# A change to a kernel

A Trainium2 kernel in Tile for eight cores. Each change is traced through the code before it is run; then its result is given, and at the end why.

## The inputs

From the reference program:

~~~python
D_MODEL = 1024
BATCH = 1
SEQ = 512
DEPTH = 2
CHUNK = 64
N_MIXERS = 2
MIX_WIDTH = D_MODEL // 2
SGU_CHUNK = 128
SGU_HEADS = 4
SGU_HEAD_DIM = MIX_WIDTH // SGU_HEADS
CONV_WIDTH = 3
N_MEM = 256
XA_HEADS = 4
XA_HEAD_DIM = MIX_WIDTH // XA_HEADS
N_EXPERTS = 16
N_GROUPS = 4
GROUP_SIZE = N_EXPERTS // N_GROUPS
TOP_K = 2
D_EXPERT = D_MODEL // 2
N_A = (DEPTH + 1) // 2
N_B = DEPTH // 2
ALPHA = (2 * DEPTH) ** 0.25
BETA = (8 * DEPTH) ** -0.25
LN_EPS = 1e-5
kernel_name = "hybrid_gmlp_shortconv_memxattn_grouped_moe"
_drawn_inputs = setup_float32
def setup_float32(seed: int = 0) -> dict:
    key = jax.random.key(0)
    ks = jax.random.split(key, 20)
    d = D_MODEL
    def nrm(k, shape, scale):
        return jax.random.normal(k, shape, jnp.float32) * scale
    x = nrm(ks[0], (BATCH, SEQ, d), 1.0)
    mem = nrm(ks[1], (BATCH, N_MEM, d), 1.0)
    w_in_a = nrm(ks[2], (N_A, d, 3 * MIX_WIDTH), d ** -0.5)
    sgu_ln_g = 1.0 + nrm(ks[3], (N_A, MIX_WIDTH), 0.02)
    sgu_ln_b = nrm(ks[4], (N_A, MIX_WIDTH), 0.02)
    sgu_w = nrm(ks[5], (N_A, SGU_HEADS, SGU_CHUNK, SGU_CHUNK), SGU_CHUNK ** -0.5)
    sgu_b = 1.0 + nrm(ks[6], (N_A, SGU_HEADS, SGU_CHUNK), 0.02)
    w_in_b = nrm(ks[7], (N_B, d, 4 * MIX_WIDTH), d ** -0.5)
    conv_w = nrm(ks[8], (N_B, CONV_WIDTH, MIX_WIDTH), CONV_WIDTH ** -0.5)
    kv_scale = jnp.concatenate([jnp.ones((MIX_WIDTH,), jnp.float32),
                                jnp.full((MIX_WIDTH,), BETA, jnp.float32)]) * (d ** -0.5)
    w_kv = nrm(ks[9], (DEPTH, d, 2 * MIX_WIDTH), 1.0) * kv_scale
    w_out = nrm(ks[10], (DEPTH, 2 * MIX_WIDTH, d), BETA * (2 * MIX_WIDTH) ** -0.5)
    ln1_g = 1.0 + nrm(ks[11], (DEPTH, d), 0.02)
    ln1_b = nrm(ks[12], (DEPTH, d), 0.02)
    router_w = nrm(ks[13], (d, N_EXPERTS), d ** -0.5)
    router_b = nrm(ks[14], (N_EXPERTS,), 0.01)
    w_gate = nrm(ks[15], (DEPTH, N_EXPERTS, d, D_EXPERT), d ** -0.5)
    w_up = nrm(ks[16], (DEPTH, N_EXPERTS, d, D_EXPERT), d ** -0.5)
    w_down = nrm(ks[17], (DEPTH, N_EXPERTS, D_EXPERT, d), BETA * D_EXPERT ** -0.5)
    ln2_g = 1.0 + nrm(ks[18], (DEPTH, d), 0.02)
    ln2_b = nrm(ks[19], (DEPTH, d), 0.02)
    return {"x": x, "mem": mem, "w_in_a": w_in_a, "sgu_ln_g": sgu_ln_g, "sgu_ln_b": sgu_ln_b,
            "sgu_w": sgu_w, "sgu_b": sgu_b, "w_in_b": w_in_b, "conv_w": conv_w,
            "w_kv": w_kv, "w_out": w_out, "ln1_g": ln1_g, "ln1_b": ln1_b,
            "router_w": router_w, "router_b": router_b, "w_gate": w_gate, "w_up": w_up,
            "w_down": w_down, "ln2_g": ln2_g, "ln2_b": ln2_b}
def setup_float32(seed=0):
    import zlib
    import numpy as np
    out = dict(_drawn_inputs(seed))
    spreads = {}
    factors = {'sgu_ln_g': 6.394, 'sgu_ln_b': 3.727, 'sgu_b': 5.247}
    for name, (base, spread) in spreads.items():
        noise = np.random.default_rng([zlib.crc32(name.encode()), seed]).standard_normal(out[name].shape)
        drawn = base * np.exp(spread * noise) if base else spread * noise
        out[name] = __import__('jax').numpy.asarray(drawn.astype(out[name].dtype))
    for name, factor in factors.items():
        out[name] = (out[name] * factor).astype(out[name].dtype)
    return out
def setup_inputs():
    return {k: jnp.asarray(v).astype(jnp.bfloat16) for k, v in setup_float32(0).items()}
~~~

## The kernel

This version passes the check below. Parts that the changes do not touch are left out, as marked.

~~~python
from contextlib import ExitStack
from concourse import mybir
import concourse.bass as bass
from concourse.masks import make_identity
BF = mybir.dt.bfloat16
F32 = mybir.dt.float32
I32 = mybir.dt.int32
SLOTS = 64
ALU = mybir.AluOpType
ACT = mybir.ActivationFunctionType
AX = mybir.AxisListType
ENG = mybir.EngineType
ALL = ("core_a", "core_b", "hbm")
G = [list(range(8))]
ALPHA = 4 ** 0.25
EPS = 1e-5
SCALE = 128 ** -0.5
def input_shard_spec():
    return {
        "x": (None, ("core_a", "core_b"), None),
        "w_kv": (None, None, ALL),
        "sgu_w": (None, None, "hbm", None),
        "sgu_b": (None, None, "hbm"),
        "w_gate": (None, ALL, None, None),
        "w_up": (None, ALL, None, None),
        "w_down": (None, ALL, None, None),
    }
def kernel(tc, ins, outs):
    nc = tc.nc
    out = outs[0]
    SYNC = mybir.DependencyInfo(mybir.DependencyClass.Sync, mybir.DependencyReason.DATA)
    with ExitStack() as st:
# ... lines 33 to 38 left out
        def ps(shape, dt, name):
            return pp.tile(shape, dt, tag="ps", name=name)
# ... lines 41 to 44 left out
        def load(o, i, **kw):
            d = nc.sync.dma_start(out=o, in_=i, **kw)
            if gate[0] is not None:
                tc.add_manual_dep(d.ins, gate[0], SYNC, reason="keep the queues clear for a collective")
                gate[0] = None
            return d
        def gate_on(trigger):
            gate[0] = trigger.ins.name
        early1 = sp.tile([128, 4096], BF, tag="cs", name="early1")
        early2 = sp.tile([128, 4096], BF, tag="rc", name="early2")
        xc32 = sp.tile([128, 1024], F32, tag="xall", name="xc32")
# ... lines 56 to 60 left out
        win0 = wp.tile([128, 8, 1536], BF, tag="win", name="win0")
        wina = ins["w_in_a"][0].rearrange("(k p) c -> p k c", p=128)
        wkvs = [ins["w_kv"][l].rearrange("(k p) c -> p k c", p=128) for l in range(2)]
        prow = sp.tile([9, 1024], BF, name="prow")
# ... lines 65 to 71 left out
        sgw = sp.tile([64, 4, 128], BF, name="sgw")
        load(sgw[:], ins["sgu_w"][0].rearrange("h i j -> i h j"))
        sgb = sp.tile([1, 4, 64], BF, name="sgb")
# ... lines 75 to 78 left out
        def load_wout(l):
            wout[l] = wp.tile([128, 8, 1024], BF, tag="wout", name=f"wout{l}")
            src = ins["w_out"][l].rearrange("(k p) c -> p k c", p=128)
            load(wout[l][:, 0:4], src[:, 0:4])
            load(wout[l][:, 4:8], src[:, 4:8])
        def load_w(dst, key, l, e, k0=0, k1=8):
            if (l, e) not in dst:
                dst[l, e] = wp.tile([128, 8, 512], BF, tag=f"w{key}{e}", name=f"w{key}{l}{e}")
            src = ins["w_gate" if key == "g" else "w_up"][l, e].rearrange("(k p) f -> p k f", p=128)
            load(dst[l, e][:, k0:k1], src[:, k0:k1])
        def load_d(l, e):
            wd[l, e] = wp.tile([128, 4, 1024], BF, tag=f"wd{e}", name=f"wd{l}{e}")
            load(wd[l, e][:], ins["w_down"][l, e].rearrange("(k p) f -> p k f", p=128))
        identf = cp.tile([128, 128], F32, name="identf")
        make_identity(nc, identf[:])
        ident = cp.tile([128, 128], BF, name="ident")
        nc.vector.tensor_copy(ident[:], identf[:])
        ones = cp.tile([128, 128], BF, name="ones")
        nc.gpsimd.memset(ones[:], 1.0)
        onesf = cp.tile([128, 64], F32, name="onesf")
        nc.gpsimd.memset(onesf[:], 1.0)
        scr = cp.tile([1, 1], F32, name="scr")
        nc.scalar.activation(scr[:], onesf[0:1, 0:1], ACT.Gelu)
        cneg = cp.tile([1, 8], BF, name="cneg")
        nc.gpsimd.memset(cneg[:], -1024.0)
        mhalf = cp.tile([128, 1], F32, name="mhalf")
        nc.gpsimd.memset(mhalf[:], -0.5)
        tri = cp.tile([128, 128], BF, name="tri")
        nc.gpsimd.affine_select(out=tri[:], in_=ones[:], compare_op=ALU.is_gt, fill=0.0,
                                base=0, pattern=[[1, 128]], channel_multiplier=-1)
        iota = cp.tile([128, 128], BF, name="iota")
# ... lines 110 to 112 left out
        selT = cp.tile([128, 4, 64], BF, name="selT")
        base16 = cp.tile([128, 16], F32, name="base16")
# ... lines 115 to 118 left out
        pairA = cp.tile([128, 128], F32, name="pairA")
        pairD = cp.tile([128, 128], F32, name="pairD")
        hI = cp.tile([128, 128], F32, name="hI")
# ... lines 122 to 125 left out
        flags = cp.tile([128, 2], F32, name="flags")
        nc.gpsimd.memset(flags[:], 1.0)
        nc.gpsimd.memset(flags[64:128, 0:1], 0.0)
        hflag = cp.tile([128, 8], F32, name="hflag")
# ... lines 130 to 133 left out
        hf = cp.tile([128, 1], F32, name="hf")
        nc.vector.tensor_copy(hf[:], flags[:, bass.ds(half_v, 1)])
        hmask = cp.tile([128, 1], F32, name="hmask")
        nc.vector.tensor_copy(hmask[:], hflag[:, bass.ds(pid_v, 1)])
        hsel = cp.tile([128, 64], F32, name="hsel")
        alphaI = cp.tile([128, 128], F32, name="alphaI")
        nc.vector.tensor_scalar(alphaI[:], identf[:], ALPHA, None, ALU.mult)
        nc.vector.tensor_copy(hsel[:], alphaI[:, bass.ds(half_v * 64, 64)])
        E = cp.tile([9, 9, 64], BF, name="E")
        nc.gpsimd.tensor_copy(E[:], ident[0:9, 0:9].unsqueeze(2).broadcast_to([9, 9, 64]))
        epsc = cp.tile([128, 3], F32, name="epsc")
        nc.gpsimd.memset(epsc[:], 0.0)
        nc.gpsimd.memset(epsc[:, 1:2], EPS)
        pwarm = pw_.tile([128, 512], F32, name="pwarm")
        def warm(n, dep=None):
            if dep is not None:
                p, w = dep.shape
                nc.tensor.matmul(pwarm[0:w, 0:16], lhsT=dep, rhs=onesf[0:p, 0:16], start=True, stop=True)
            for _ in range(n):
                nc.tensor.matmul(pwarm[:], lhsT=ident[:], rhs=ident[:].unsqueeze(1).broadcast_to([128, 4, 128]),
                                 start=True, stop=True)
        prm = sp.tile([32, 128], BF, name="prm")
        nc.gpsimd.dma_start(out=prm[0:16, :], in_=ins["ln1_g"][:, :].rearrange("l (k f) -> (l k) f", f=128))
        nc.gpsimd.dma_start(out=prm[16:32, :], in_=ins["ln1_b"][:, :].rearrange("l (k f) -> (l k) f", f=128))
        rwb = sp.tile([128, 8, 16], BF, name="rwb")
        nc.gpsimd.dma_start(out=rwb[:], in_=ins["router_w"][:, :].rearrange("(k p) e -> p k e", p=128))
        rbb = sp.tile([64, 16], BF, name="rbb")
        nc.gpsimd.dma_start(out=rbb[:], in_=ins["router_b"][:].unsqueeze(0).broadcast_to([64, 16]))
        cw12 = sp.tile([12, 128], BF, name="cw12")
        nc.gpsimd.dma_start(out=cw12[:], in_=ins["conv_w"][0].rearrange("w (c p) -> (w c) p", p=128))
        def copy(i, o, in_):
            if i % 2 == 0:
                return nc.vector.tensor_copy(o, in_)
            return nc.scalar.copy(o, in_)
        kva, vv = {}, {}
        kvs = sp.tile([128, 2, 256], BF, name="kvs")
        def preload(fn):
            nc.scalar.activation(scr[:], onesf[0:1, 0:1], fn)
        def kv_mm(l):
            pkv = ps([128, 256], F32, "pkv")
            for k in range(8):
                mm = nc.tensor.matmul(pkv[:], lhsT=wkv[:, l, k, :], rhs=memT[:, k, :], start=k == 0, stop=k == 7)
            (nc.scalar.copy if l else nc.vector.tensor_copy)(kvs[:, l, :], pkv[:])
            return mm
        def kv_send(l, cc, r):
            return cc.remote_dma_broadcast_einops(kva[l][:], kvs[:, l, :], remote_sem=r, repeat="R p f -> S p R f")
        def make_v(l):
            vv[l] = sp.tile([128, 2, 512], BF, name=f"vv{l}")
            for mt in range(2):
                pt = ps([128, 512], BF, "pv")
                for h in range(4):
                    nc.tensor.transpose(pt[:, h * 128:(h + 1) * 128], kva[l][:, 4 + h, mt * 128:(mt + 1) * 128], ident[:])
                copy(mt if l == 0 else 1, vv[l][:, mt, :], pt[:])
        def score_mm(l, qT):
            pss = ps([128, 2, 256], F32, "pss")
            for hp in range(2):
                for par in range(2):
                    h = 2 * hp + par
                    nc.tensor.matmul(pss[par * 64:par * 64 + 64, hp, :], lhsT=qT[:, h, :], rhs=kva[l][:, h, :],
                                     start=True, stop=True)
            nmx = sp.tile([128, 2], F32, tag="nmx", name="nmx")
            nc.vector.tensor_reduce(nmx[:], pss[:], axis=AX.X, op=ALU.max, negate=True)
            return pss, nmx
        def score_exp(pss, nmx):
            p_ = sp.tile([128, 2, 256], F32, tag="p_", name="p_")
            sm = sp.tile([128, 2], F32, tag="sm", name="sm")
            for hp in range(2):
                nc.scalar.activation(p_[:, hp, :], pss[:, hp, :], ACT.Exp, bias=nmx[:, hp:hp + 1],
                                     accum_out=sm[:, hp:hp + 1])
            return p_, sm
        def softmax_norm(p_, sm):
            rs = sp.tile([128, 2], F32, tag="rs", name="rs")
            nc.vector.reciprocal(rs[:], sm[:])
            pb = sp.tile([128, 2, 256], BF, tag="pb", name="pb")
            nc.vector.tensor_scalar(pb[:, 0, :], p_[:, 0, :], rs[:, 0:1], None, ALU.mult)
            nc.scalar.activation(pb[:, 1, :], p_[:, 1, :], ACT.Copy, scale=rs[:, 1:2])
            return pb
        def attend_T(pb):
            ppT = ps([128, 4, 128], BF, "ppT")
            for hp in range(2):
                for mt in range(2):
                    nc.tensor.transpose(ppT[:, hp * 2 + mt, :], pb[:, hp, mt * 128:(mt + 1) * 128], ident[:])
            pT = sp.tile([128, 4, 128], BF, tag="pT", name="pT")
            nc.vector.tensor_copy(pT[:], ppT[:])
            return pT
        def attend_V(l, pT):
            xaT = sp.tile([128, 4, 64], BF, tag="xaT", name=f"xaT{l}")
            px = ps([128, 4, 64], F32, "px")
            for h in range(4):
                hp, par = h // 2, h % 2
                for mt in range(2):
                    nc.tensor.matmul(px[:, h, :], lhsT=vv[l][:, mt, h * 128:(h + 1) * 128],
                                     rhs=pT[:, hp * 2 + mt, par * 64:par * 64 + 64], start=mt == 0, stop=mt == 1)
            nc.scalar.copy(xaT[:], px[:])
            return xaT
        lnp = {}
        COL = ((0, 256), (256, 384), (384, 512))
        def ln_row(i, key):
            pr_ = ps([128, 512], F32, f"plr{i}")
            for h in range(2):
                nc.tensor.matmul(pr_[64 * h:64 * h + 64, :], lhsT=E[:, i, :], rhs=prow[:, 512 * h:512 * h + 512],
                                 start=True, stop=True)
            lnp[key] = sp.tile([128, 512], BF, name=f"{key[0]}_{key[1]}")
            nc.scalar.copy(lnp[key][:], pr_[:])
        def ln_stats(pos_):
            n = len(pos_)
            stt = sp.tile([128, n, 6], F32, tag="stt", name="stt")
            for c, po in enumerate(pos_):
                nc.vector.bn_stats(stt[:, c, :], po[:])
            mv = sp.tile([128, 2], F32, tag="mv", name="mv")
            nc.vector.bn_aggr(mv[:], stt[:].rearrange("p n s -> p (n s)"))
            return mv
        def ln_pst(mv):
            pst = ps([128, 4], F32, "pst")
            nc.tensor.matmul(pst[:, 0:2], lhsT=pairA[:], rhs=mv[:], start=True, stop=True)
            nc.tensor.matmul(pst[:, 2:3], lhsT=pairD[:], rhs=mv[:, 0:1], start=True, stop=True)
            return pst
        def ln_finish(pos_, pst, g):
            ms = sp.tile([128, 3], F32, tag="ms", name="ms")
            nc.vector.tensor_tensor(ms[:], pst[:, 0:3], epsc[:], ALU.add)
            rstd = sp.tile([128, 1], F32, tag="rstd", name="rstd")
            nc.vector.scalar_tensor_tensor(rstd[:], ms[:, 2:3], ms[:, 2:3], ms[:, 1:2], ALU.mult, ALU.add)
            nc.gpsimd.tensor_tensor(rstd[:], rstd[:], mhalf[:], ALU.pow)
            t_ = sp.tile([128, 512], F32, tag="t_", name="t_")
            for c, po in enumerate(pos_):
                sl = slice(*COL[c]) if len(pos_) > 1 else slice(0, 512)
                nc.vector.scalar_tensor_tensor(t_[:, sl], po[:], ms[:, 0:1], g[:, sl], ALU.subtract, ALU.mult)
            return t_, ms, rstd
        def out_mm(l, po, c, src, k, stop=False):
            for h in range(2):
                nc.tensor.matmul(po[c][64 * h:64 * h + 64, :], lhsT=src,
                                 rhs=wout[l][:, k, 512 * h + COL[c][0]:512 * h + COL[c][1]], start=False, stop=stop)
        def mixer_tail(l, po, xaT, loads, mid=None):
            for c in range(3):
                for k in range(4):
                    out_mm(l, po, c, xaT[:, k, :], 4 + k, k == 3)
            mv = ln_stats(po)
            r_ = sp.tile([128, 512], F32, tag="r_", name="r_")
            for c in range(3):
                nc.scalar.copy(r_[:, COL[c][0]:COL[c][1]], po[c][:])
            warm(2)
            pst = ln_pst(mv)
            rT = sp.tile([128, 4, 128], F32, tag="rT", name="rT")
            for c in range(3):
                k0, k1 = COL[c][0] // 128, COL[c][1] // 128
                prT = ps([128, k1 - k0, 128], F32, f"prT{c}")
                for kk in range(k0, k1):
                    nc.tensor.transpose(prT[:, kk - k0, :], r_[:, kk * 128:(kk + 1) * 128], identf[:])
                nc.scalar.copy(rT[:, k0:k1, :], prT[:])
            t_, ms, rstd = ln_finish(po, pst, lnp["ln1_g", l])
            warm(1)
            pl = ps([64, 16], F32, "pl")
            for kk in range(4):
                for h in range(2):
                    nc.tensor.matmul(pl[:], lhsT=rT[:, kk, 64 * h:64 * h + 64], rhs=gbW[:, l, 4 * h + kk, 0:16],
                                     start=h + kk == 0, stop=h + kk == 4)
            x1b = sp.tile([128, 512], BF, tag="x1b", name=f"x1b{l}")
            xall = sp.tile([128, 2, 8, 256], BF, tag="xall", name=f"xall{l}")
            call = sp.tile([128, 4, 17], F32, tag="call", name=f"call{l}")
            comb = sp.tile([64, 17], F32, tag="comb", name=f"comb{l}")
            if l == 0:
                kva[1] = sp.tile([128, 8, 256], BF, name="kva1")
            with tc.collective(replica_groups=G, shared_outs=[xall[:], call[:]] + ([kva[1][:]] if l == 0 else []),
                               sems=4 - l) as cc:
                incs = []
                for c in range(2):
                    sl = slice(256 * c, 256 * c + 256)
                    nc.scalar.activation(x1b[:, sl], t_[:, sl], ACT.Copy, scale=rstd[:])
                    incs.append(cc.remote_dma_broadcast_einops(
                        xall[:, c], x1b[:, sl], remote_sem=cc.sems[c],
                        repeat="R (t p) f -> S (R p) t f", sizes={"t": 8}))
                rb_ = cc.sems[2]
                sc = sp.tile([64, 16], F32, tag="sc", name="sc")
                nc.vector.scalar_tensor_tensor(sc[:], cb[:, l, 0:16], ms[0:64, 0:1], pl[:], ALU.mult, ALU.subtract)
                nc.vector.scalar_tensor_tensor(sc[:], sc[:], rstd[0:64, :], cb[:, l, 16:32], ALU.mult, ALU.subtract)
                nc.scalar.activation(sc[:], sc[:], ACT.Exp)
                preload(ACT.Silu)
                nc.vector.tensor_scalar(sc[:], sc[:], 1.0, None, ALU.add)
                nc.vector.reciprocal(sc[:], sc[:])
                sel = sp.tile([64, 4, 4], F32, tag="sel", name="sel")
                self_ = sel[:].rearrange("p a b -> p (a b)")
                nc.vector.tensor_tensor(self_, sc[:], rbs[:], ALU.add)
                pr = sp.tile([64, 4, 6], F32, tag="pr", name="pr")
                nc.vector.tensor_tensor(pr[:, :, 0:3], sel[:, :, 0:3], sel[:, :, 1:4], ALU.add)
                nc.vector.tensor_tensor(pr[:, :, 3:5], sel[:, :, 0:2], sel[:, :, 2:4], ALU.add)
                nc.vector.tensor_tensor(pr[:, :, 5:6], sel[:, :, 0:1], sel[:, :, 3:4], ALU.add)
                gs = sp.tile([64, 4], F32, tag="gs", name="gs")
                nc.vector.tensor_reduce(gs[:], pr[:], axis=AX.X, op=ALU.max)
                gm = sp.tile([64, 1], F32, tag="gm", name="gm")
# ... lines 323 to 325 left out
                top = sp.tile([64, 8], F32, tag="top", name="top")
# ... lines 327 to 333 left out
                else:
                    warm(4)
                    warm(3, sc[:])
                    warm(2, gs[:])
                inc2 = cc.remote_dma_broadcast_einops(call[:], comb[:], remote_sem=rb_,
                                                      repeat="R (t p) f -> S (R p) t f", sizes={"t": 4})
                if l == 0:
                    inc3 = kv_send(1, cc, cc.sems[3])
                gate_on(cbi)
                loads()
                for c in range(2):
                    cc.wait_inc(cc.sems[c], incs[c], acquire=[xall[:, c]])
                cc.wait_inc(rb_, inc2, acquire=[call[:]])
                if l == 0:
                    cc.wait_inc(cc.sems[3], inc3, acquire=[kva[1][:]])
            warm(2, comb[:, 0:16])
            return t_, rstd, xall, call
        def extra_pass(l, pos, xall, cmb, cs):
            D = sp.tile([128, 4, 2, 128], BF, tag="D", name="Dx")
            for t in range(4):
                for e in range(2):
                    nc.vector.tensor_scalar(D[:, t, e, :], iota[:], pos[:, t, e:e + 1], None, ALU.is_equal)
            xeT = sp.tile([128, 8, 256], BF, tag="xeT", name="xeTx")
            for d in range(8):
                h, kk = d // 4, d % 4
                pg = ps([128, 256], F32, "pgx")
                for t in range(4):
                    nc.tensor.matmul(pg[:], lhsT=xall[:, kk // 2, 4 * h + t, (kk % 2) * 128:(kk % 2 + 1) * 128],
                                     rhs=D[:, t, :, :].rearrange("p e s -> p (e s)"), start=t == 0, stop=t == 3)
                nc.vector.tensor_scalar(xeT[:, d, :], pg[:], gbT[:, 1, l, d:d + 1], None, ALU.add)
            y = sp.tile([128, 2, 1024], BF, tag="y", name="yx")
            S = sp.tile([128, 8, 128], BF, tag="S", name="Sx")
            ws = sp.tile([128, 2], F32, tag="ws", name="wsx")
            for e in range(2):
                pgt = ps([128, 4, 128], F32, "pgtx")
                put = ps([128, 4, 128], F32, "putx")
                for w, pt in ((wg[l, e], pgt), (wu[l, e], put)):
                    for f in range(4):
                        for k in range(8):
                            nc.tensor.matmul(pt[:, f, :], lhsT=w[:, k, f * 128:(f + 1) * 128],
                                             rhs=xeT[:, k, e * 128:(e + 1) * 128], start=k == 0, stop=k == 7)
                sg = sp.tile([128, 4, 128], F32, tag="sg", name="sgx")
                nc.scalar.activation(sg[:], pgt[:], ACT.Exp, scale=-1.0)
                nc.vector.tensor_scalar(sg[:], sg[:], 1.0, None, ALU.add)
                nc.vector.reciprocal(sg[:], sg[:])
                nc.vector.tensor_tensor(sg[:], sg[:], pgt[:], ALU.mult)
                hT = sp.tile([128, 4, 128], BF, tag=f"hT{e}", name=f"hTx{e}")
                nc.vector.tensor_tensor(hT[:], sg[:], put[:], ALU.mult)
                pw = ps([128, 1], F32, "pwx")
                for t in range(4):
                    nc.tensor.matmul(pw[:], lhsT=D[:, t, e, :], rhs=cmb[:, t, e:e + 1], start=t == 0, stop=t == 3)
                nc.vector.tensor_copy(ws[:, e:e + 1], pw[:])
                for i in range(2):
                    py = ps([128, 512], F32, "pyx")
                    for f in range(4):
                        nc.tensor.matmul(py[:], lhsT=hT[:, f, :], rhs=wd[l, e][:, f, 512 * i:512 * i + 512],
                                         start=f == 0, stop=f == 3)
                    nc.vector.tensor_scalar(y[:, e, 512 * i:512 * i + 512], py[:], ws[:, e:e + 1], None, ALU.mult)
            pS = ps([128, 8, 128], BF, "pSx")
            for t in range(4):
                for e in range(2):
                    nc.tensor.transpose(pS[:, t * 2 + e, :], D[:, t, e, :], ident[:])
            nc.vector.tensor_copy(S[:], pS[:])
            for q in range(8):
                h, t = q // 4, q % 4
                pc = ps([128, 512], F32, "pcx")
                for e in range(2):
                    nc.tensor.matmul(pc[:], lhsT=S[:, t * 2 + e, :], rhs=y[:, e, 512 * h:512 * h + 512],
                                     start=e == 0, stop=e == 1)
                nc.vector.tensor_tensor(cs[:, q, :], cs[:, q, :], pc[:], ALU.add)
        def overflow(l, cnt, pos, xall, cmb, x1):
            rv = nc.values_load(cnt[0:1, 0:1], min_val=0, max_val=512)
            with tc.If(rv > SLOTS):
                cs = sp.tile([128, 8, 512], BF, tag="cs", name="csx")
                nc.vector.memset(cs[:], 0.0)
                passes = nc.snap((nc.values_load(cnt[0:1, 0:1], min_val=0, max_val=512) - 1) // SLOTS)
                with tc.For_i(0, passes):
                    nc.vector.tensor_scalar(pos[:], pos[:], float(SLOTS), None, ALU.subtract)
                    extra_pass(l, pos, xall, cmb, cs)
                rx = [sp.tile([128, 4, 512], BF, tag=tg, name=f"rcx{n}") for n, tg in enumerate(("xeT", "y"))]
                with tc.collective(replica_groups=G, shared_outs=[rx[0][:], rx[1][:]], sems=1) as cc:
                    inc = 0
                    for n in range(2):
                        inc += cc.remote_dma_broadcast_einops(rx[n][:], cs[:, 4 * n:4 * n + 4, :], remote_sem=cc.sems[0],
                                                              rearrange="R (S p) t f -> S (R p) t f")
                    cc.wait_inc(cc.sems[0], inc, acquire=[rx[0][:], rx[1][:]])
                pf = ps([128, 512], F32, "pfx")
                for t in range(4):
                    for h in range(2):
                        nc.tensor.matmul(pf[64 * h:64 * h + 64, :], lhsT=selT[:, t, :], rhs=rx[h][:, t, :],
                                         start=t == 0, stop=t == 3)
                nc.vector.scalar_tensor_tensor(x1[:], pf[:], 1.0 / ALPHA, x1[:], ALU.mult, ALU.add)
        def moe(l, t_, rstd, xall, call, loads):
            me = pid_v * 2
            mk = sp.tile([128, 4, 2], BF, tag="mk", name="mk")
            nc.vector.tensor_scalar(mk[:], call[:, :, bass.ds(me, 2)], 0.0, None, ALU.is_gt)
            ppos = ps([128, 4, 2], F32, "ppos")
            nc.tensor.matmul(ppos[:], lhsT=ones[0:1, :], rhs=cneg[:], start=True, stop=False)
            for t in range(3):
                nc.tensor.matmul(ppos[:, t + 1:4, :], lhsT=ones[:],
                                 rhs=mk[:, t, :].unsqueeze(1).broadcast_to([128, 3 - t, 2]), start=False, stop=False)
            nc.tensor.matmul(ppos[:], lhsT=tri[:], rhs=mk[:], start=False, stop=True)
            pos = sp.tile([128, 4, 2], F32, tag="pos", name="pos")
            nc.vector.scalar_tensor_tensor(pos[:], mk[:], 1024.0, ppos[:], ALU.mult, ALU.add)
            D = sp.tile([128, 4, 2, 128], BF, tag="D", name="D")
            for t in range(4):
                for e in range(2):
                    nc.vector.tensor_scalar(D[:, t, e, :], iota[:], pos[:, t, e:e + 1], None, ALU.is_equal)
            xeT = sp.tile([128, 8, 256], BF, tag="xeT", name="xeT")
            where = {}
            for ds_ in ((0, 1), (2, 3), (4, 5), (6,), (7,)):
                pg = ps([128, len(ds_), 256], F32, f"pg{ds_[0]}")
                for n, d in enumerate(ds_):
                    where[d] = (pg[:, n, :], n == 0, n == len(ds_) - 1)
            def gather(d, t):
                h, kk = d // 4, d % 4
                dst, first, last = where[d]
                nc.tensor.matmul(dst, lhsT=xall[:, kk // 2, 4 * h + t, (kk % 2) * 128:(kk % 2 + 1) * 128],
                                 rhs=D[:, t, :, :].rearrange("p e s -> p (e s)"), start=t == 0 and first,
                                 stop=t == 3 and last)
            def evac(d, eng):
                if eng == 0:
                    nc.vector.tensor_scalar(xeT[:, d, :], where[d][0], gbT[:, 1, l, d:d + 1], None, ALU.add)
                else:
                    nc.scalar.activation(xeT[:, d, :], where[d][0], ACT.Identity, bias=gbT[:, 1, l, d:d + 1])
            warm(1)
            for t in range(4):
# ... lines 461 to 471 left out
            x1 = sp.tile([128, 512], F32, tag="x1", name=f"x1_{l}")
            nc.vector.scalar_tensor_tensor(x1[:], t_[:], rstd[:], lnp["ln1_b", l][:], ALU.mult, ALU.add)
            rg = sp.tile([128, 4, 1], F32, tag="rg", name="rg")
            nc.vector.reciprocal(rg[:], call[:, :, 16:17])
            cmb = sp.tile([128, 4, 2], BF, tag="cmb", name="cmb")
            nc.vector.tensor_tensor(cmb[:], call[:, :, bass.ds(me, 2)], rg[:].broadcast_to([128, 4, 2]), ALU.mult)
            mka = sp.tile([128, 4, 16], BF, tag="mka", name="mka")
            nc.gpsimd.tensor_scalar(mka[:], call[:, :, 0:16], 0.0, None, ALU.is_gt)
            hT = {}
            for e in range(2):
                pgt = ps([128, 4, 128], F32, "pgt")
                put = ps([128, 4, 128], F32, "put")
                for w, pt in ((wg[l, e], pgt), (wu[l, e], put)):
                    for f in range(4):
                        for k in range(8):
                            nc.tensor.matmul(pt[:, f, :], lhsT=w[:, k, f * 128:(f + 1) * 128],
                                             rhs=xeT[:, k, e * 128:(e + 1) * 128], start=k == 0, stop=k == 7)
                sg = sp.tile([128, 4, 128], F32, tag="sg", name="sg")
                nc.scalar.activation(sg[:], pgt[:], ACT.Silu)
                hT[e] = sp.tile([128, 4, 128], BF, tag=f"hT{e}", name=f"hT{e}")
                nc.vector.tensor_tensor(hT[e][:], sg[:], put[:], ALU.mult)
                if e == 0:
                    pcnt = ps([128, 16], F32, "pcnt")
                    for t in range(4):
                        nc.tensor.matmul(pcnt[:], lhsT=ones[:], rhs=mka[:, t, :], start=t == 0, stop=t == 3)
                    cnt = sp.tile([128, 1], I32, tag="cnt", name="cnt")
                    nc.vector.tensor_reduce(cnt[:], pcnt[:], axis=AX.X, op=ALU.max)
            preload(ACT.Exp)
            pw = ps([128, 2], F32, "pw")
            for e in range(2):
                for t in range(4):
                    nc.tensor.matmul(pw[:, e:e + 1], lhsT=D[:, t, e, :], rhs=cmb[:, t, e:e + 1], start=t == 0, stop=t == 3)
            ws = sp.tile([128, 2], F32, tag="ws", name="ws")
            nc.vector.tensor_copy(ws[:], pw[:])
            pS = ps([128, 8, 128], BF, "pS")
            for t in range(4):
                for e in range(2):
                    nc.tensor.transpose(pS[:, t * 2 + e, :], D[:, t, e, :], ident[:])
            S = sp.tile([128, 8, 128], BF, tag="S", name="S")
            nc.vector.tensor_copy(S[:], pS[:])
            y = sp.tile([128, 2, 1024], BF, tag="y", name="y")
            def down(i, e):
                py = ps([128, 512], F32, "py")
                for f in range(4):
                    nc.tensor.matmul(py[:], lhsT=hT[e][:, f, :], rhs=wd[l, e][:, f, 512 * i:512 * i + 512],
                                     start=f == 0, stop=f == 3)
                if e == 0:
                    nc.vector.tensor_scalar(y[:, e, 512 * i:512 * i + 512], py[:], ws[:, e:e + 1], None, ALU.mult)
                else:
                    nc.scalar.activation(y[:, e, 512 * i:512 * i + 512], py[:], ACT.Copy, scale=ws[:, e:e + 1])
            down(0, 0)
            down(0, 1)
            down(1, 0)
            cs = sp.tile([128, 8, 512], BF, tag="cs", name="cs")
            rc = sp.tile([128, 8, 512], BF, tag="rc", name="rc")
            pieces = ((0, 2), (2, 4), (4, 6), (6, 7), (7, 8))
            with tc.collective(replica_groups=G, shared_outs=[rc[:]], sems=5) as cc:
                incs = []
                for n, (a, b) in enumerate(pieces):
                    for q in range(a, b):
                        h, t = q // 4, q % 4
                        pc = ps([128, 512], F32, "pc")
                        for e in range(2):
                            mm = nc.tensor.matmul(pc[:], lhsT=S[:, t * 2 + e, :], rhs=y[:, e, 512 * h:512 * h + 512],
                                                  start=e == 0, stop=e == 1)
                        last = copy(t, cs[:, q, :], pc[:])
                    if n == 0:
                        down(1, 1)
                    incs.append(cc.remote_dma_broadcast_einops(
                        rc[:, a:b, :], cs[:, a:b, :], remote_sem=cc.sems[n],
                        rearrange="R (S p) t f -> S (R p) t f"))
                gate_on(last)
                loads()
                for n, (a, b) in enumerate(pieces):
                    cc.wait_inc(cc.sems[n], incs[n], acquire=[rc[:, a:b, :]])
            overflow(l, cnt, pos, xall, cmb, x1)
            pf = ps([128, 512], F32, "pf")
            nc.tensor.matmul(pf[:], lhsT=alphaI[:], rhs=x1[:], start=True, stop=False)
            for t in range(4):
                for h in range(2):
                    nc.tensor.matmul(pf[64 * h:64 * h + 64, :], lhsT=selT[:, t, :], rhs=rc[:, 4 * h + t, :],
                                     start=False, stop=t == 3)
            return pf
        def zT(dst_ps, win, c0, rhs, cs_=range(4)):
            for c in cs_:
                for k in (0, 1, 4, 5, 2, 3, 6, 7):
                    nc.tensor.matmul(dst_ps[:, c, :], lhsT=win[:, k, c0 + c * 128:c0 + (c + 1) * 128], rhs=rhs(k),
                                     start=k == 0, stop=k == 7)
        warm(3)
        ptx = ps([128, 8, 128], BF, "ptx")
        for k in range(8):
            nc.tensor.transpose(ptx[:, k, :], xc[:, k * 128:(k + 1) * 128], ident[:])
        nc.scalar.copy(xT, ptx[:])
        nc.gpsimd.tensor_copy(xc32[:], xc)
        warm(1)
        for t in range(2):
            pt = ps([128, 8, 128], BF, "pmem")
            for k in range(8):
                nc.tensor.transpose(pt[:, k, :], mem_sb[:, t, k * 128:(k + 1) * 128], ident[:])
            copy(t, memT[:, :, t * 128:(t + 1) * 128], pt[:])
        xoT = sp.tile([128, 8, 64], BF, name="xoT")
        nc.vector.tensor_copy(xoT[:], xT[:, :, bass.ds(half_v * 64, 64)])
        warm(2)
        kva[0] = sp.tile([128, 8, 256], BF, name="kva0")
        kv_mm(0)
        with tc.collective(replica_groups=G, shared_outs=[kva[0][:]], sems=1) as cc:
            cc.wait_inc(cc.sems[0], kv_send(0, cc, cc.sems[0]), acquire=[kva[0][:]])
        sgr = []
        for c in range(2):
            pg_ = ps([128, 512], F32, "psg")
            for h in range(2):
                nc.tensor.matmul(pg_[64 * h:64 * h + 64, :], lhsT=E[:, 8, :], rhs=prow[:, 512 * c:512 * c + 512],
                                 start=True, stop=True)
            t_ = sp.tile([128, 512], BF, name=f"sgr{c}")
            nc.scalar.copy(t_[:], pg_[:])
            sgr.append(t_)
        pwT = ps([128, 4, 64], BF, "pwT")
        for h in range(4):
            nc.tensor.transpose(pwT[:, h, :], sgw[:, h, :], ident[0:64, 0:64])
        wsT = sp.tile([128, 4, 64], BF, name="wsT")
        nc.vector.tensor_scalar(wsT[:], pwT[:], hf[:], None, ALU.mult)
        pgb = ps([128, 32], BF, "pgb")
        nc.tensor.transpose(pgb[:], prm[:], ident[0:32, 0:32])
        gbT = sp.tile([128, 2, 2, 8], F32, name="gbT")
        nc.vector.tensor_copy(gbT[:].rearrange("p a l k -> p (a l k)"), pgb[:])
        rw = sp.tile([128, 8, 16], F32, name="rw")
        nc.vector.tensor_copy(rw[:], rwb[:])
        gbW = sp.tile([128, 2, 8, 32], F32, name="gbW")
        for l in range(2):
            for a in range(2):
                gw = nc.vector.tensor_tensor(gbW[:, l, :, 16 * a:16 * a + 16], rw[:],
                                             gbT[:, a, l, :].unsqueeze(2).broadcast_to([128, 8, 16]), ALU.mult)
        gate_on(gw)
        load(win0[:, :, 0:512], wina[:, :, 0:512])
# ... lines 606 to 609 left out
        dg = sp.tile([128, 12, 128], BF, name="dg")
# ... lines 611 to 614 left out
        pcw = ps([128, 12], BF, "pcw")
        nc.tensor.transpose(pcw[:], cw12[:], ident[0:12, 0:12])
        cwf = sp.tile([128, 12], F32, name="cwf")
        nc.vector.tensor_copy(cwf[:], pcw[:])
        vg = sp.tile([128, 512], F32, tag="r_", name="vg")
        nc.scalar.activation(vg[:], pv[:], ACT.Gelu)
        rmin = sp.tile([64, 1], F32, name="rmin")
        nc.vector.tensor_reduce(rmin[:], rbb[:], axis=AX.X, op=ALU.min)
        rbs = sp.tile([64, 16], F32, name="rbs")
        nc.vector.tensor_scalar(rbs[:], rbb[:], rmin[:], 1.0, ALU.subtract, ALU.add)
        vst = sp.tile([128, 6], F32, name="vst")
        nc.vector.bn_stats(vst[:], vg[:])
        vmv = sp.tile([128, 2], F32, name="vmv")
        nc.vector.bn_aggr(vmv[:], vst[:])
        vr = sp.tile([128, 1], F32, name="vr")
        nc.vector.tensor_scalar(vr[:], vmv[:, 1:2], EPS, None, ALU.add)
        nc.gpsimd.tensor_tensor(vr[:], vr[:], mhalf[:], ALU.pow)
        for i in range(12):
            nc.gpsimd.tensor_scalar(dg[:, i, :], ident[:], cwf[:, i:i + 1], None, ALU.mult)
        vt = sp.tile([128, 512], F32, tag="t_", name="vt")
        nc.vector.scalar_tensor_tensor(vt[:], vg[:], vmv[:, 0:1], sgr[0][:], ALU.subtract, ALU.mult)
        ln_row(0, ("ln1_g", 0))
        ln_row(2, ("ln1_b", 0))
        v32 = sp.tile([128, 512], F32, tag="x1", name="v32")
        nc.vector.scalar_tensor_tensor(v32[:], vt[:], vr[:], sgr[1][:], ALU.mult, ALU.add)
        vhi = sp.tile([128, 512], BF, name="vhi")
        nc.scalar.copy(vhi[:], v32[:])
# ... lines 642 to 644 left out
        qT = sp.tile([128, 4, 64], BF, tag="qT", name="qT0")
        nc.vector.tensor_scalar(qT[:], pq[:], SCALE, None, ALU.mult)
        vlo = sp.tile([128, 512], BF, name="vlo")
        nc.vector.tensor_tensor(vlo[:], v32[:], vhi[:], ALU.subtract)
        cb = sp.tile([64, 2, 32], F32, name="cb")
# ... lines 650 to 659 left out
        uT = sp.tile([128, 4, 64], F32, name="uT")
# ... lines 661 to 668 left out
        tok32 = sp.tile([128, 4, 64], F32, name="tok32")
        nc.vector.tensor_tensor(tok32[:], uT[:], pm[:], ALU.mult)
        tokT = sp.tile([128, 4, 64], BF, tag="tokT", name="tokT0")
        nc.vector.tensor_copy(tokT[:], tok32[:])
        tokL = sp.tile([128, 4, 64], BF, name="tokL")
# ... lines 674 to 688 left out
        def late_rows():
            ln_row(4, ("ln2_g", 0))
            ln_row(6, ("ln2_b", 0))
        t_, rstd, xall, call = mixer_tail(0, po, xaT, lambda: load_w(wg, "g", 0, 1), late_rows)
        load_w(wu, "u", 0, 1)
        load_d(0, 0)
        load_d(0, 1)
        win1 = wp.tile([128, 8, 2048], BF, tag="win", name="win1")
# ... lines 697 to 699 left out
        def win1_loads():
            load(win1[:, :, 0:512], winb[:, :, 0:512])
            load_wout(1)
        pf = moe(0, t_, rstd, xall, call, win1_loads)
        mv = ln_stats([pf])
        t_, ms, rstd = ln_finish([pf], ln_pst(mv), lnp["ln2_g", 0])
        make_v(1)
        warm(5)
        x2b = sp.tile([128, 512], BF, name="x2b")
        x2T = sp.tile([128, 4, 128], BF, name="x2T")
        for c in range(2):
            sl = slice(256 * c, 256 * c + 256)
            nc.vector.scalar_tensor_tensor(x2b[:, sl], t_[:, sl], rstd[:], lnp["ln2_b", 0][:, sl], ALU.mult, ALU.add)
            ptx = ps([128, 2, 128], BF, "ptx2")
            for k in range(2):
                nc.tensor.transpose(ptx[:, k, :], x2b[:, (2 * c + k) * 128:(2 * c + k + 1) * 128], ident[:])
            nc.scalar.copy(x2T[:, 2 * c:2 * c + 2, :], ptx[:])
        x2 = sp.tile([128, 512], F32, name="x2")
        nc.vector.scalar_tensor_tensor(x2[:], t_[:], rstd[:], lnp["ln2_b", 0][:], ALU.mult, ALU.add)
        def x2k(k):
            return x2T[:, k % 4, 64 * (k // 4):64 * (k // 4) + 64]
        pq = ps([128, 4, 64], F32, "pq1")
        zT(pq, win1, 1536, x2k)
        qT = sp.tile([128, 4, 64], BF, tag="qT", name="qT1")
# ... lines 724 to 728 left out
        cg = sp.tile([128, 4, 64], F32, name="cg")
# ... lines 730 to 733 left out
        hb = sp.tile([128, 4, 66], BF, name="hb")
        hbi = nc.vector.tensor_tensor(hb[:, :, 2:66], cg[:], pxt[:], ALU.mult)
        hl = sp.tile([128, 4, 2], BF, name="hl")
        hli = nc.vector.tensor_copy(hl[:], hb[:, :, 64:66])
        pb = softmax_norm(p_, sm)
        hall = sp.tile([128, 8, 8], BF, name="hall")
        with tc.collective(replica_groups=G, shared_outs=[hall[:]], sems=1) as cc:
            (r,) = cc.sems
            inc = cc.remote_dma_broadcast_einops(hall[:], hl[:].rearrange("p c f -> p (c f)"), remote_sem=r,
                                                 repeat="R p f -> S p R f")
            cc.wait_inc(r, inc, acquire=[hall[:]])
        pbg = ps([128, 4, 64], F32, "pbg")
        zT(pbg, win1, 0, x2k)
        bg = sp.tile([128, 4, 64], F32, name="bg")
# ... lines 748 to 750 left out
        for c in range(3):
            nc.tensor.matmul(po[c][:], lhsT=alphaI[:], rhs=x2[:, COL[c][0]:COL[c][1]], start=True, stop=False)
        xaT = attend_V(1, pT)
        ln_row(1, ("ln1_g", 1))
# ... lines 755 to 764 left out
        tokT = sp.tile([128, 4, 64], BF, tag="tokT", name="tokT1")
        nc.vector.tensor_tensor(tokT[:], bg[:], pcv[:], ALU.mult)
        for k in range(4):
            for c in range(3):
                out_mm(1, po, c, tokT[:, k, :], k)
        t_, rstd, xall, call = mixer_tail(1, po, xaT, lambda: load_w(wg, "g", 1, 1))
        load_w(wu, "u", 1, 1)
        load_d(1, 0)
        load_d(1, 1)
        pf = moe(1, t_, rstd, xall, call, lambda: None)
        ln_row(5, ("ln2_g", 1))
        ln_row(7, ("ln2_b", 1))
        gate[0] = None
        mv = ln_stats([pf])
        t_, ms, rstd = ln_finish([pf], ln_pst(mv), lnp["ln2_g", 1])
        ob = sp.tile([128, 512], BF, name="ob")
        oall = wp.tile([128, 2, 8, 256], BF, tag="win", name="oall")
        with tc.collective(replica_groups=G, shared_outs=[oall[:]], sems=2) as cc:
            incs = []
            for c in range(2):
                sl = slice(256 * c, 256 * c + 256)
                nc.vector.scalar_tensor_tensor(ob[:, sl], t_[:, sl], rstd[:], lnp["ln2_b", 1][:, sl], ALU.mult, ALU.add)
                incs.append(cc.remote_dma_broadcast_einops(oall[:, c], ob[:, sl], remote_sem=cc.sems[c],
                                                           repeat="R p f -> S p R f"))
            for c in range(2):
                cc.wait_inc(cc.sems[c], incs[c], acquire=[oall[:, c]])
        ov = out[0].rearrange("(r p) (h c f) -> h c p r f", p=64, h=2, c=2)
        for c in range(2):
# ... lines 793 to 796 left out
~~~

## The check

Each version is built for the chip and then run in the instruction-level simulator with its race detector on. The run must end, and the outputs must be finite and agree with the reference within bounds. A version can fail by a data race, a semaphore race, a deadlock, NaN or inf, wrong values, a read of memory that it has not written, or a refusal by the build. The simulator fills memory that was never written with NaN and refuses most reads of bytes that still belong to an earlier tile. Tile gives a tile its slot at its first write; tiles of one tag take their slots in the order in which the code first writes them, while other ready work may be reordered; a deadlock over slots is found when the kernel is built.

## Change 1, to the kernel above

~~~diff
--- before.py
+++ after.py
@@ -401,7 +401,7 @@
                     nc.tensor.matmul(pc[:], lhsT=S[:, t * 2 + e, :], rhs=y[:, e, 512 * h:512 * h + 512],
                                      start=e == 0, stop=e == 1)
                 nc.vector.tensor_tensor(cs[:, q, :], cs[:, q, :], pc[:], ALU.add)
-        def overflow(l, cnt, pos, xall, cmb, x1):
+        def overflow(l, cnt, pos, xall, cmb, pf):
             rv = nc.values_load(cnt[0:1, 0:1], min_val=0, max_val=512)
             with tc.If(rv > SLOTS):
                 cs = sp.tile([128, 8, 512], BF, tag="cs", name="csx")
@@ -417,12 +417,10 @@
                         inc += cc.remote_dma_broadcast_einops(rx[n][:], cs[:, 4 * n:4 * n + 4, :], remote_sem=cc.sems[0],
                                                               rearrange="R (S p) t f -> S (R p) t f")
                     cc.wait_inc(cc.sems[0], inc, acquire=[rx[0][:], rx[1][:]])
-                pf = ps([128, 512], F32, "pfx")
                 for t in range(4):
                     for h in range(2):
                         nc.tensor.matmul(pf[64 * h:64 * h + 64, :], lhsT=selT[:, t, :], rhs=rx[h][:, t, :],
-                                         start=t == 0, stop=t == 3)
-                nc.vector.scalar_tensor_tensor(x1[:], pf[:], 1.0 / ALPHA, x1[:], ALU.mult, ALU.add)
+                                         start=False, stop=False)
         def moe(l, t_, rstd, xall, call, loads):
             me = pid_v * 2
             mk = sp.tile([128, 4, 2], BF, tag="mk", name="mk")
@@ -544,9 +542,9 @@
                 loads()
                 for n, (a, b) in enumerate(pieces):
                     cc.wait_inc(cc.sems[n], incs[n], acquire=[rc[:, a:b, :]])
-            overflow(l, cnt, pos, xall, cmb, x1)
             pf = ps([128, 512], F32, "pf")
             nc.tensor.matmul(pf[:], lhsT=alphaI[:], rhs=x1[:], start=True, stop=False)
+            overflow(l, cnt, pos, xall, cmb, pf)
             for t in range(4):
                 for h in range(2):
                     nc.tensor.matmul(pf[64 * h:64 * h + 64, :], lhsT=selT[:, t, :], rhs=rc[:, 4 * h + t, :],
@@ -775,11 +773,12 @@
         ln_row(5, ("ln2_g", 1))
         ln_row(7, ("ln2_b", 1))
         gate[0] = None
-        mv = ln_stats([pf])
-        t_, ms, rstd = ln_finish([pf], ln_pst(mv), lnp["ln2_g", 1])
         ob = sp.tile([128, 512], BF, name="ob")
         oall = wp.tile([128, 2, 8, 256], BF, tag="win", name="oall")
         with tc.collective(replica_groups=G, shared_outs=[oall[:]], sems=2) as cc:
+            cc.rebase()
+            mv = ln_stats([pf])
+            t_, ms, rstd = ln_finish([pf], ln_pst(mv), lnp["ln2_g", 1])
             incs = []
             for c in range(2):
                 sl = slice(256 * c, 256 * c + 256)
~~~

### Trace

1. The hunks in order.
 - Hunk 1: the last parameter of `overflow` becomes `pf`, a PSUM tile, instead of `x1`.
 - Hunk 2: the private tile `pfx` (tag `ps`) goes, with its VectorE update of `x1`. The eight matmuls over `rx` write the caller's bank with `start=False, stop=False`.
 - Hunk 3: in `moe`, `pf` is allocated and seeded by the `alphaI` matmul before the call to `overflow`.
 - Hunk 4: at the end, `cc.rebase()` is added, and `ln_stats`, `ln_pst` and `ln_finish` move into the last collective (`oall`, two semaphores).

2. Is the `If` body live with this data? `cnt` is the largest of 16 expert counts. 512 tokens with two experts each give 1024 picks, a mean of 64 = `SLOTS`. Any imbalance makes `rv > SLOTS` true, so the body must be taken as executed, and its arithmetic matters.

3. Arithmetic of the new sum. Before, with C the product of `selT` and `rx`, `x1` became x1 + C/ALPHA, and `alphaI` times it gave ALPHA·x1 + C. Now the seed `nc.tensor.matmul(pf[:], lhsT=alphaI[:], rhs=x1[:], start=True, stop=False)` gives ALPHA·x1, the overflow matmuls add C, and the `rc` matmuls add the main part. The factor `1.0 / ALPHA` goes with the multiplication that it cancelled. Does another reader need the corrected `x1`? In the printed lines of `moe` only the seed reads it, and `v32` shares just the tag, earlier in the program. The sums are the same except for rounding.

4. Written bits of the bank. `pf` is [128, 512] fp32, 2048 bytes, a whole bank. The seed has `start=True` on all 128 partitions and 512 columns, so it clears the bank's bits in four quadrants and sets all of them. At t=0, h=0 the overflow matmul writes partitions 0–63 with `start=False`: bits set, so it adds. At t=0, h=1 it writes 64–127 and adds. At t=3 the same. Then come the `rc` matmuls, also `start=False`, ending with `stop=t == 3`. The Trainium skill's PSUM page says that a matmul without the first flag accumulates where the bit is set, and that the last flag has no observable effect on hardware; `stop=False` in the body leaves nothing unfinished, since the `rc` matmuls after it end with `stop=t == 3` on both halves. If the body is skipped, the group is the seed plus the `rc` matmuls, as before.

5. Can another `start=True` clear these bits while the group is open? `extra_pass` opens groups in `pgx`, `pgtx`, `putx`, `pwx`, `pyx`, `pSx` and `pcx`. Each is its own tile under tag `ps`, and PSUM tiles are padded to one bank, so none shares the bank of `pf` while `pf` is live. `pf` is read later by `ln_stats`, so it stays live through the `If` and the `For_i`. `pwarm` is a tile of another pool and is also separate. A clear reaches only its own 2 KiB bank, which closes this.

6. Order of the accesses to `pf`. All writers are TensorE, and matmuls there start and complete in program order. The halves 0–63 and 64–127 are different column tiles with the full 128-row contraction, not different row tiles, so the two-row-tile collision does not arise. The readers are `bn_stats` and `scalar_tensor_tensor` on VectorE, each after the final `rc` matmul by Tile's dependency on the same tensor. Nothing reads `pf` between seed and end.

7. Do slots of `ps` run out with one more held over the body? The size of `pp` is in lines left out. Inside `extra_pass` the order of first writes is eight `pgx`, then per expert `pgtx`, `putx`, `pwx`, two `pyx`, then `pSx` and eight `pcx`. The reader of each is printed: `pgx` is drained into `xeT`, `pgtx` by `sg`, `putx` by `hT`, `pwx` by `ws`, `pyx` by `y`, `pSx` by `S`, `pcx` by `cs`. No drain needs a tile first written later; `pgtx` ends without `putx`. So one free slot besides `pf` is enough to progress. Elsewhere, `moe` creates five `pg` tiles that are filled by `gather`; the filling loop is partly left out, but this suggests a larger pool. The seed itself needs only a slot freed by a `pc` tile, and each `pc` is drained by `copy`. No cycle appears.

8. The removed `pfx` and its VectorE update carried one ordering: the body before the seed, through `x1`. That is not needed now, since the seed reads `x1` only as written in `moe`. `rx` is still acquired by `cc.wait_inc(cc.sems[0], inc, acquire=[rx[0][:], rx[1][:]])` before its matmuls, so they see landed data. New operands: lhsT `selT` bf16 [128, 64] and rhs `rx` bf16 [128, 512] into fp32 PSUM, the shapes of the printed `rc` matmuls; the fp32 seed followed by bf16 matmuls is legal since accumulation is fp32.

9. Is the core-uniform branch altered? `cnt` is still taken from `call` for all experts, so all cores take or skip the inner collective together.

10. The last hunk. `ms`, `rstd` and `t_` are now made inside the `with`, before the `ob` writes that use `t_[:, sl]` and `rstd[:]`; names and order fit. `ln_pst` writes a `ps` tile and `ln_finish` runs GpSimd's pow inside a collective; `mixer_tail` and `moe` also interleave compute, PSUM tiles and sends in theirs. Does a wait in this collective precede the moved work? No: the two `cc.wait_inc` calls stay after both broadcasts, so `incs` is complete and the semaphore targets are unchanged.

11. Does an earlier entry expose `oall` early? It takes tag `win`, last held by `win1`, whose printed reads are the layer-1 `zT` calls, long before the second `moe`. Peers write `oall` only; the moved code reads `pf`, the statistics tiles and `lnp`. There is no overlap. `ob` is written after `t_` and sent after that.

12. `cc.rebase()` takes no tensor or semaphore. Its definition is not printed and the Trainium skill does not say what it does. Whether it moves a scheduling base or something else, the data and semaphore lines around it stay consistent; it remains as residual uncertainty.

13. Weighing: no fault was found. The riskiest new access is the `start=False` accumulation into `pf` inside the conditional loop region; it is closed by the full-bank seed with `start=True` issued before `overflow(l, cnt, pos, xall, cmb, pf)`. Left over are the unseen pool size and `rebase`. The forecast is that the version passes.

Verdict before the run: it passes the check (chance of passing: 84 in 100).

### Result

The version deadlocked.

~~~text
concourse.bass_interp.DeadlockException: Deadlock detected!
Tile pgx_1131 (needed by I-1108, BassTileLoopBlock from kernel.py::410) is waiting for a slot of tag 'ps' of pool 'ps' (bufs=7); only 1 of that tag's slots is held (by pf_1049), but this control-flow block can't start until as many are free as its body uses.
If the tiles on a line above must be live at the same time, raise bufs= for their tag or give some of them another tag.
Core 0, ins I-1408, InstRemoteDMABroadcastHostgenTriggerAnt from kernel.py::414 deadlocked waiting for instruction I-1266, InstTensorScalarPtr from kernel.py::391 to start in instruction I-1408
Core 0, ins I-1408, InstRemoteDMABroadcastHostgenTriggerAnt from kernel.py::414 deadlocked waiting for instruction I-1108, BassTileLoopBlock from kernel.py::410 to start in instruction I-1408
Core 0, ins I-1408, InstRemoteDMABroadcastHostgenTriggerAnt from kernel.py::414 deadlocked waiting for instruction I-1136, InstTensorScalarPtr from kernel.py::363 to start in instruction I-1408
Core 0, ins I-1409, InstRegisterAlu from kernel.py::414 deadlocked waiting for instruction I-1408, InstRemoteDMABroadcastHostgenTriggerAnt from kernel.py::414 to start in instruction I-1409
Core 0, ins I-1410, InstRemoteDMABroadcastHostgenTriggerAnt from kernel.py::417 deadlocked waiting for instruction I-1385, InstTensorTensor from kernel.py::403 to complete in instruction I-1410
Core 0, ins I-1410, InstRemoteDMABroadcastHostgenTriggerAnt from kernel.py::417 deadlocked waiting for instruction I-1389, InstTensorTensor from kernel.py::403 to complete in instruction I-1410
Core 0, ins I-1410, InstRemoteDMABroadcastHostgenTriggerAnt from kernel.py::417 deadlocked waiting for instruction I-1408, InstRemoteDMABroadcastHostgenTriggerAnt from kernel.py::414 to complete in instruction I-1410
Core 0, ins I-1410, InstRemoteDMABroadcastHostgenTriggerAnt from kernel.py::417 d
~~~

## Trying a fix

The message says that the block of line 410, `with tc.For_i(0, passes):`, cannot start: `pf_1049` holds one of the 7 slots of tag `ps`, and the block wants as many free as its body uses. One `extra_pass` first writes eight `pgx` tiles and many more, so its body likely counts all 7; with `pf` held, 6 remain. Hunk 3 set this off: the seed comes before `overflow`, and the `rc` matmuls and readers come after it. Step 7 counted the loop's tiles one by one, but the block starts only when the slots it needs are free together. The lines 363, 391, 403, 414 and 417 only wait behind the loop; the message is cut at its end. A repair needs a full bank outside tag `ps`. `pwarm` is [128, 512] fp32 and unused between the seed and the statistics, so both layers can accumulate there.

~~~diff
--- before.py
+++ after.py
@@ -543,5 +543,5 @@
                 for n, (a, b) in enumerate(pieces):
                     cc.wait_inc(cc.sems[n], incs[n], acquire=[rc[:, a:b, :]])
-            pf = ps([128, 512], F32, "pf")
+            pf = pwarm
             nc.tensor.matmul(pf[:], lhsT=alphaI[:], rhs=x1[:], start=True, stop=False)
             overflow(l, cnt, pos, xall, cmb, pf)
~~~

No `ps` tile made by `moe` then spans the loop, so all 7 slots can be free. The seed's `start=True` clears and rewrites the whole `pwarm` bank. `extra_pass` never calls `warm`, and `warm(5)` comes after the layer-0 readers, so Tile makes it wait for them; layer 1 has no later `warm` in the printed lines. The new risk is a bank with a long life shared with the warm matmuls. `cc.rebase()` may hide a second fault. Chance of passing: 84 in 100.

The patched version passed the check.

The pass confirms that moving `pf` to `pwarm` cures the deadlock and keeps the accumulation; no chip ran it. Layer 0's `warm(5)` now waits for the last reads of `pf`. Hunk 4 was not tested alone. Two statements are wrong: lines 363, 391 and 403 do not "only wait behind the loop" but lie in its body, and "A repair needs a full bank outside tag `ps`" overlooks a body that takes fewer tiles.

## Why change 1 failed

The deciding rule is in the message: this control-flow block starts as one unit, only when as many slots of tag `ps` are free as its body uses, here all 7. Before the change, both `pfx` and `pf` were first written after the `tc.For_i` body, and Tile gives a slot at the first write, so neither held one while the loop waited to start. In the code the loop came first, then `pfx`, then the seed of `pf`, and tiles of one tag take their slots in the order in which the code first writes them.

On a chip. The build stops while the instructions are being ordered, so no program exists and nothing reaches a chip.

The trace in hindsight. Step 7 went wrong. It asked the right question and closed it with "one free slot besides `pf` is enough to progress". That assumes each tile in the loop takes its slot separately as earlier ones drain, as in straight-line code; it was never checked that a loop block starts as one unit and needs its slots free together. It also left the pool size open.

The printed code bounds that size: `pwarm` is a [128, 512] fp32 tile in another pool, one whole bank, and the PSUM page gives 8 banks, so `ps` has at most 7. Step 7 lists the first writes without adding them up: 8 `pgx`, 10 in the expert loop, one `pSx` and 8 `pcx` make 27. That sum against 7, with `pf` held across `tc.For_i`, would have raised the doubt.

Step 8 said of the ordering of the body before the seed that it is "not needed now". For the values that holds, but in the passing kernel the same ordering left the slot of `pf` free while the loop ran. Step 7's "No cycle appears" and step 13's "no fault was found" rest on these two errors, although step 5 had noted that `pf` stays live through the `If` and the `For_i`.

The arithmetic and written-bits steps, 3 and 4, stand, and the patched version keeps that accumulation, now in the bank of `pwarm`.

To carry over. When a change keeps a tile, in PSUM or in SBUF, live across a `tc.For_i` or `tc.If` whose body does not use it, count the tiles of its tag that the body uses and that hold no slot yet: the message shows that the block starts only with its whole need free, so a body that fills the tag with such tiles cannot share it with the tile kept live.
